# A change to a kernel

A Trainium2 kernel in raw Bass. Each change is traced through the code before it is run; then its result is given, and at the end why.

## The inputs

From the reference program:

~~~python
D_MODEL = 1024
BATCH = 1
SEQ = 256
DEPTH = 2
EPS = 1e-6
HEAD_DIM = 64
ROPE_THETA = 10000.0
BLOCK = 128
SWA_HEADS = 8
SWA_KV_HEADS = 2
SWA_WINDOW = BLOCK
DSA_HEADS = 8
DSA_KV_HEADS = 2
IDX_HEADS = 4
IDX_DIM = 64
DSA_TOPK = 256
RET_HEADS = 4
RET_KEY_DIM = 64
RET_VAL_DIM = 128
RET_CHUNK = 128
POOL_WINDOWS = (2, 4, 8, 16)
POOL_GROUP_DIM = 128
N_BRANCH = 4
BRANCH_WIDTH = 512
MEM_LEN = 256
X_HEADS = 4
X_HEAD_DIM = D_MODEL // X_HEADS
D_FF = (7 * D_MODEL) // 2
N_EXPERTS = 8
TOP_K = 2
IN_SIZES = (
    SWA_HEADS * HEAD_DIM, SWA_KV_HEADS * HEAD_DIM, SWA_KV_HEADS * HEAD_DIM,
    DSA_HEADS * HEAD_DIM, DSA_KV_HEADS * HEAD_DIM, DSA_KV_HEADS * HEAD_DIM,
    IDX_HEADS * IDX_DIM, IDX_DIM, IDX_HEADS,
    RET_HEADS * RET_KEY_DIM, RET_HEADS * RET_KEY_DIM, RET_HEADS * RET_VAL_DIM, RET_HEADS * RET_VAL_DIM,
    len(POOL_WINDOWS) * POOL_GROUP_DIM,
    N_BRANCH * D_MODEL,
)
D_IN = sum(IN_SIZES)
kernel_name = "hybrid_gated_parallel_mixer_block"
def setup_inputs(seed: int = 0) -> dict:
    key = jax.random.key(seed)
    ks = jax.random.split(key, 24)
    f32 = jnp.float32
    n_dense = (DEPTH + 1) // 2
    n_moe = DEPTH // 2
    n_pool = len(POOL_WINDOWS)
    xw = X_HEADS * X_HEAD_DIM
    def dense(k, shape, fan_in):
        return jax.random.normal(k, shape, f32) * (fan_in ** -0.5)
    def gain(k, shape, scale=0.02):
        return 1.0 + scale * jax.random.normal(k, shape, f32)
    return {
        "x": jax.random.normal(ks[0], (BATCH, SEQ, D_MODEL), f32),
        "mem": jax.random.normal(ks[1], (BATCH, MEM_LEN, D_MODEL), f32),
        "positions": jnp.arange(SEQ, dtype=jnp.int32)[None, :]
        + jax.random.randint(ks[2], (BATCH, 1), 0, 1024, dtype=jnp.int32),
        "norm_mix": gain(ks[3], (DEPTH, D_MODEL)),
        "w_in": dense(ks[4], (DEPTH, D_MODEL, D_IN), D_MODEL),
        "attn_sink": 0.5 * jax.random.normal(ks[5], (DEPTH, SWA_HEADS), f32),
        "w_branch": dense(ks[6], (DEPTH, N_BRANCH, BRANCH_WIDTH, D_MODEL), BRANCH_WIDTH),
        "w_out": dense(ks[7], (DEPTH, D_MODEL, D_MODEL), D_MODEL),
        "pool_w": dense(ks[8], (DEPTH, n_pool, POOL_GROUP_DIM, POOL_GROUP_DIM), POOL_GROUP_DIM),
        "pool_scale": gain(ks[9], (DEPTH, n_pool * POOL_GROUP_DIM), 0.1),
        "norm_cross": gain(ks[10], (DEPTH, D_MODEL)),
        "norm_mem": gain(ks[11], (DEPTH, D_MODEL)),
        "w_xq": dense(ks[12], (DEPTH, D_MODEL, xw), D_MODEL),
        "w_xkv": dense(ks[13], (DEPTH, D_MODEL, 2 * xw), D_MODEL),
        "w_xo": dense(ks[14], (DEPTH, xw, D_MODEL), xw),
        "norm_ffn": gain(ks[15], (DEPTH, D_MODEL)),
        "dense_w_gu": dense(ks[16], (n_dense, D_MODEL, 2 * D_FF), D_MODEL),
        "dense_w_down": dense(ks[17], (n_dense, D_FF, D_MODEL), D_FF),
        "router_w": dense(ks[18], (n_moe, D_MODEL, N_EXPERTS), D_MODEL),
        "moe_w_gu": dense(ks[19], (n_moe, N_EXPERTS, D_MODEL, 2 * D_FF), D_MODEL),
        "moe_w_down": dense(ks[20], (n_moe, N_EXPERTS, D_FF, D_MODEL), D_FF),
        "norm_final": gain(ks[21], (D_MODEL,)),
    }
def setup_inputs(seed=0):
    import zlib
    import numpy as np
    out = dict(_drawn_inputs(seed))
    spreads = {}
    factors = {'attn_sink': 4.372, 'norm_cross': 2.667, 'norm_final': 2.747}
    for name, (base, spread) in spreads.items():
        noise = np.random.default_rng([zlib.crc32(name.encode()), seed]).standard_normal(out[name].shape)
        drawn = base * np.exp(spread * noise) if base else spread * noise
        out[name] = __import__('jax').numpy.asarray(drawn.astype(out[name].dtype))
    for name, factor in factors.items():
        out[name] = (out[name] * factor).astype(out[name].dtype)
    return out
~~~

## The kernel

This version passes the check below. Parts that the changes do not touch are left out, as marked.

~~~python
import math
from contextlib import ExitStack
import numpy as np
import concourse.bass as bass
from concourse import mybir
F32 = mybir.dt.float32
F32R = mybir.dt.float32r
I32 = mybir.dt.int32
U32 = mybir.dt.uint32
ALU = mybir.AluOpType
ACT = mybir.ActivationFunctionType
AX = mybir.AxisListType
P = 128
# ... lines 14 to 29 left out
SLOTS = 6
CYCLE = 6
LEAD = 5
# ... lines 33 to 35 left out
UNIT = 512
XUNITS = 4
XW = [1024, 1024, 1024, 512]
# ... lines 39 to 47 left out
        for half in range(2):
# ... lines 49 to 69 left out
        self.sem, self.steps = sem, list(steps)
# ... lines 71 to 95 left out
def build(nc, x_in, mem_in, positions, norm_mix, w_in, attn_sink, w_branch, w_out, pool_w, pool_scale,
# ... lines 97 to 107 left out
    CH = {c.name: c for c in CHUNKS}
# ... lines 109 to 120 left out
    with ctx:
# ... lines 122 to 127 left out
        def sem(name):
            return ctx.enter_context(nc.semaphore(name))
# ... lines 130 to 134 left out
        raw, low_in_place = sb_shared("raw", [P, SLOTS, 4, UNIT], "low_in_place", [P, SLOTS, 4, UNIT])
        w_hi = sb("w_hi", [P, SLOTS, 4, UNIT], F32R)
# ... lines 137 to 164 left out
        eps_sb = sb("eps_sb", [P, 1])
# ... lines 166 to 182 left out
        rrt = sb("rrt", [P, NT, 4])
# ... lines 184 to 215 left out
        final_gain = raw[:, SLOTS - 1, 0:2, :].rearrange("p a n -> p (a n)")
# ... lines 217 to 233 left out
        gain_rows = area_b[0:72, 1024:1024 + P]
# ... lines 235 to 238 left out
        red2 = view(area_b, 256, NT, 32)
        over = view(area_b, 320, NT, 32)
        inv_freq = view(area_b, 384, 32)
        bank = [ctx.enter_context(nc.psum_tensor(f"bank{i}", [P, 512], F32)) for i in range(8)]
        def acc(c, t):
# ... lines 244 to 251 stand in the diff
        final_landed = sem("final_landed")
        stored = sem("stored")
        raw_landed = [sem(f"raw_landed{i}") for i in range(SLOTS)]
        kv_landed = [sem(f"kv_landed{i}") for i in range(2)]
        hi_done = sem("hi_done")
        lo_done = sem("lo_done")
        block_used = sem("block_used")
# ... lines 259 to 262 left out
        consts_ready = sem("consts_ready")
# ... lines 264 to 334 left out
        def number(b):
            return b[0] * CYCLE + b[1]
# ... lines 337 to 361 left out
        def chunk_source(name, i, layer):
            rows = slice(i * 512, (i + 1) * 512)
            def w1(a, lo, n):
                return a[layer, rows, lo:lo + n].rearrange("(k p) n -> p k n", p=P)
            if name == "kv":
                return w1(w_in, 512, 256)
            if name == "kv second":
                return w1(w_in, 1280, 256)
            starts = {"pu": (3396, 512), "idx": (1536, 324), "bq": (768, 512), "aq": (0, 512), "rqk": (1860, 512),
                      "rv": (2372, 512), "rg": (2884, 512)}
            if name in starts:
                return w1(w_in, *starts[name])
            if name.startswith("gate"):
                branch, half = "ABCD".index(name[4]), int(name[5])
                return w1(w_in, 3908 + branch * 1024 + half * 512, 512)
            if name.startswith("up"):
                branch, half = "ABCD".index(name[2]), int(name[3])
                return w_branch[layer, branch, :, half * 512:(half + 1) * 512].rearrange("(k p) n -> p k n", p=P)
            lo = int(name[-1]) * 512
            return w1({"out": w_out, "xkv": w_xkv, "xq": w_xq, "xo": w_xo}[name[:-1]], lo, 512)
# ... lines 382 to 385 left out
        def down_source(w, e, unit, half):
            return w[bass.ds(e, 1), bass.ds(unit * UNIT, UNIT), half * 512:(half + 1) * 512].rearrange(
                "a (k p) n -> p (a k) n", p=P)
        def expert_source(e, o):
            which, v, i = JOB[o]
            if which == "d":
                row = v * XW[0] + i * 2 * P
                return moe_w_down[0, bass.ds(e, 1), row:row + 2 * P, :].rearrange("a (k p) n -> p (a k) n", p=P)
# ... lines 394 to 410 left out
        def used_at(b):
            return number(b) + (1 + SLOTS)
# ... lines 413 to 429 left out
        def f32_of(ap):
            return ap.bitcast(F32)
        @block.sync
        def _(sp):
            def start(dst, src, landed=inputs_landed):
                sp.dma_start(dst, src).then_inc(landed, 16)
            def load_block(b, src, width=UNIT):
                sp.wait_ge(block_used, number(b) + 1)
                sp.dma_start(raw[:, slot(b), :, 0:width], src).then_inc(raw_landed[slot(b)], 16)
            def load_expert(e, o, base, after_use=False):
                b = (base, o)
                if after_use:
                    sp.wait_ge(block_used, number(b) + 1)
                else:
                    sp.wait_ge(lo_done, number(b) + 1)
                sp.dma_start(expert_raw(b).rearrange("p (k n) -> p k n", n=XW[JOB[o][1]] if JOB[o][0] != "d" else D),
                             expert_source(e, o)).then_inc(raw_landed[slot(b)], 16)
            def load_planned(n):
                layer, c, i = PLANNED[n]
                if layer == "dense":
                    which, u, j = c
                    if which == "d":
                        load_block((0, n), down_source(dense_w_down, 0, u, j))
                    else:
                        load_block((0, n), gu_source(dense_w_gu, 0, u, "gu".index(which), j))
                elif c.name == "kv":
                    load_block((0, n), chunk_source("kv", i, layer), 256)
# ... lines 457 to 469 stand in the diff
            load_planned(2)
            load_planned(3)
            start(tok[:, :, :], mem_in[0].rearrange("(t p) d -> p t d", p=P), mem_landed)
            start(rw[:, :, :], router_w[0].rearrange("(k p) e -> p k e", p=P))
            start(sink_sb[:, :, :], attn_sink.rearrange("(a l) h -> a l h", a=1).broadcast_to([P, DEPTH, 8]))
            start(pw[:, :, :], pool_w[0].rearrange("g c d -> c g d"), pool_w_landed)
            for n in range(4, LAYER_BLOCKS):
                load_planned(n)
            start(pw[:, :, :], pool_w[1].rearrange("g c d -> c g d"), pool_w_landed)
            for n in range(LAYER_BLOCKS, LAYER_BLOCKS + MIX_BLOCKS):
                load_planned(n)
# ... lines 481 to 483 left out
            for o in range(len(JOB)):
                load_expert(0, o, job_base(0), o < SLOTS)
# ... lines 486 to 503 left out
            for o in range(LEAD):
                sp.wait_ge(lo_done, number((job_base(n_more + E), o)) + 1)
                sp.sem_inc(raw_landed[o], 16)
            sp.wait_ge(lo_done, number((job_base(n_more + E), SLOTS - 1)) + 1)
# ... lines 508 to 514 left out
        def _(gp):
# ... lines 516 to 522 left out
            step(gp.memset(eps_sb[:, :], EPS))
# ... lines 524 to 527 left out
            gp.sem_inc(consts_ready, 1)
# ... lines 529 to 533 left out
            gp.sem_inc(consts_ready, 1)
# ... lines 535 to 561 left out
            gp.affine_select(out=mask_a[:, :], in_=mask_c[:, :], compare_op=ALU.is_ge, fill=NEG, base=-1,
                             pattern=[[1, T]], channel_multiplier=-1).then_inc(consts_ready, 1)
            def shape_decay():
# ... lines 565 to 569 left out
                gp.tensor_scalar(decay[:, :, :], decay[:, :, :], 0.125, None, ALU.mult).then_inc(consts_ready, 1)
# ... lines 571 to 600 left out
            gp.affine_select(out=triu, in_=ones, compare_op=ALU.is_gt, fill=0.0, base=0,
                             pattern=[[1, P]], channel_multiplier=-1).then_inc(consts_ready, 1)
# ... lines 603 to 630 left out
        def _(act):
            def hi(b, width=UNIT):
                act.wait_ge(raw_landed[slot(b)], landed_at(b))
                act.wait_ge(block_used, number(b) + 1)
                act.activation(w_hi[:, slot(b), :, 0:width], raw[:, slot(b), :, 0:width], ACT.Copy).then_inc(hi_done, 1)
            def expert_hi_of(b):
                act.wait_ge(raw_landed[slot(b)], landed_at(b))
                act.wait_ge(block_used, number(b) + 1)
                act.activation(expert_hi(b), expert_raw(b), ACT.Copy).then_inc(hi_done, 1)
            def hi_planned(n):
                if n >= len(PLANNED):
                    expert_hi_of((EXPERTS_BASE, n - len(PLANNED)))
                    return
                layer, c, i = PLANNED[n]
                if layer == "dense":
                    hi((0, n))
                    return
                if c.name == "kv":
                    act.wait_ge(kv_landed[i], (layer + 1) * 16)
                hi((0, n), c.n)
            def square_sum(src, junk, own, turn, step):
                act.activation(junk[:, 0, :], src[:, 0, :], ACT.Square, accum_out=ss[:, 0:1]).then_inc(own.sem, 1)
                act.wait_ge(own.sem, own.at(turn, step))
            def root_of_mean(own, other, turn, step):
                act.wait_ge(other.sem, other.at(turn, step))
                act.activation(rt[:, :], ss[:, :], ACT.Sqrt, bias=eps_sb[:, 0:1], scale=1.0 / D).then_inc(own.sem, 1)
# ... lines 657 to 672 left out
            def split_rows(layer, name, dst, t):
                act.wait_ge(small_full.sem, full_at(layer, name))
                act.activation(dst[:, :, t * P:(t + 1) * P],
                                         small(layer, name)[:, :].rearrange("p (k n) -> p k n", k=4), ACT.Copy).then_inc(act_hi.sem, 1)
            def split_pair(layer, name, dst, q):
                act.wait_ge(small_full.sem, full_at(layer, name))
                act.activation(dst[:, 0, 2 * q:2 * q + 2, :],
                                         small(layer, name)[:, :].rearrange("p (k n) -> p k n", k=2), ACT.Copy).then_inc(act_hi.sem, 1)
# ... lines 681 to 684 left out
            def copy_small(layer, name, dst, n):
                act.wait_ge(small_full.sem, full_at(layer, name))
                src = small(layer, name)[:, 0:n * P].rearrange("p (k n) -> p k n", k=n)
                act.activation(dst, src, ACT.Copy).then_inc(bank_sem(layer, name), 1)
            def evac(layer, c, dst, rs, func=ACT.Copy):
                act.wait_ge(block_used, chunk_at(layer, c.name))
# ... lines 691 to 725 left out
            def retention_sums(layer):
# ... lines 727 to 733 left out
                act.activation(rrt[:, :, :], rss[:, :, :], ACT.Sqrt, bias=eps_sb[:, 0:1], scale=1.0 / P).then_inc(ret_act.sem, 1)
# ... lines 735 to 745 left out
            def queries(layer, q):
                act.wait_ge(small_full.sem, full_at(layer, f"xq{q}"))
                act.activation(qT_x[:, 2 * q:2 * q + 2, :],
                               small(layer, f"xq{q}")[:, :].rearrange("p (k n) -> p k n", k=2), ACT.Copy).then_inc(bank_sem(layer, f"xq{q}"), 1)
            def first_layer_extras(name, i):
                if (name, i) == ("pu", 0):
                    act.wait_ge(consts_ready, 2)
# ... lines 753 to 755 left out
                elif (name, i) == ("pu", 1):
                    for q in range(4):
                        act.wait_ge(small_full.sem, full_at(0, f"w{q}"))
                        act.activation(memT[:, 2 * q:2 * q + 2, :], small(0, f"w{q}")[:, :].rearrange("p (k n) -> p k n", k=2),
                                       ACT.Copy).then_inc(bank_sem(0, f"w{q}"), 1)
# ... lines 761 to 768 left out
            def work(layer, name, i):
# ... lines 770 to 778 left out
                elif at == ("idx", 1):
                    if layer == 0:
                        act.wait_ge(trig_step, TRIG_SINES)
                    for j in range(2):
                        act.wait_ge(small_full.sem, full_at(layer, f"pool{j}"))
                        (act.activation(pooled_t[:, 2 * j:2 * j + 2, :],
                                               small(layer, f"pool{j}")[:, :].rearrange("p (g n) -> p g n", g=2), ACT.Copy)).then_inc(bank_sem(layer, f"pool{j}"), 1)
# ... lines 786 to 842 left out
                elif at == ("upA1", 0):
                    act.wait_ge(block_used, chunk_at(layer, "upA1"))
# ... lines 845 to 849 left out
                elif at == ("upB1", 0):
                    act.wait_ge(block_used, chunk_at(layer, "upB1"))
# ... lines 852 to 902 left out
            def router_rows(name, q):
                act.wait_ge(small_full.sem, full_at(1, name))
                for i, k in enumerate((2 * q, 2 * q + 1)):
                    ins = act.activation(feed_t[:, k, :], small(1, name)[:, i * T:(i + 1) * T], ACT.Copy,
                                         scale=gain_at(1, "ffn", k))
                ins.then_inc(bank_sem(1, name), 1)
            def dense_work(which, u, i):
# ... lines 910 to 913 left out
                if which == "g" and i == 1:
# ... lines 915 to 918 left out
                    act.wait_ge(block_used, used_at(dense_block("g", u, 1)))
# ... lines 920 to 929 left out
            def hidden_turned(u, first):
                act.wait_ge(dense_tr.sem, dense_tr.at(u, "tr"))
                for t in range(NT):
                    src = bank[first + t][:, :].rearrange("p (k n) -> p k n", k=4)
                    ins = act.activation(hidden_t(0, u)[:, :, t * P:(t + 1) * P], src, ACT.Copy)
                ins.then_inc(dense_hi.sem, 1)
            def expert_work(j, o, first):
                which, v, i = JOB[o]
                turn = j * XUNITS + v
                if which == "g" and last_piece(v, i):
                    act.wait_ge(block_used, used_at((job_base(j), o)))
# ... lines 941 to 947 left out
                elif first and (which, v, i) == ("d", 0, 1):
                    act.wait_ge(tables_full, 1)
                    act.activation(last_pick_t, bank[4][:, P:P + T].rearrange("p (t n) -> p t n", t=NT), ACT.Copy).then_inc(last_pick_turned, 1)
# ... lines 951 to 954 left out
                elif (which, v, i) == ("d", XUNITS - 1, 1):
                    gathered(j + 1, 1)
                    act.wait_ge(block_used, used_at((job_base(j), o)))
# ... lines 958 to 960 left out
                    act.activation(y_sb[:, 0:512], bank[6][:, :], ACT.Copy, scale=gate_now[:, 0:1])
                    act.activation(y_sb[:, 512:1024], bank[7][:, :], ACT.Copy, scale=gate_now[:, 0:1]).then_inc(y_copied.sem, 1)
            def expert_turned(turn, v):
                act.wait_ge(ffn_tr.sem, ffn_tr.at(turn, "tr"))
                for h in range(XW[v] // 512):
                    ins = act.activation(expert_hid_t(0, v)[:, 4 * h:4 * h + 4, :],
                                         bank[4 + h][:, :].rearrange("p (k n) -> p k n", k=4), ACT.Copy)
                ins.then_inc(ffn_hi.sem, 1)
            def gathered(j, i):
                act.wait_ge(gather_full.sem, gather_full.at(j, ("low", "high")[i]))
                for k in range(4):
                    ins = act.activation(stat0[:, 0, 4 * i + k, 0:P], bank[4 + i][:, k * P:(k + 1) * P], ACT.Copy,
                                         scale=gain_at(1, "ffn", 4 * i + k))
                ins.then_inc(gather_hi.sem, 1)
            def expert_job(j, first):
                for o in range(len(JOB)):
                    expert_work(j, o, first)
                    if first and JOB[o] == ("g", 0, 1):
# ... lines 979 to 993 stand in the diff
                    if layer == 0:
                        first_layer_extras(c.name, i)
                    if (layer, c.name, i) != (DEPTH - 1, "xo1", 1):
                        hi_planned(layer * LAYER_BLOCKS + c.numbers[i] + LEAD)
                if layer == 0:
                    for n, step in enumerate(DENSE):
                        dense_work(*step)
                        hi_planned(MIX_BLOCKS + n + LEAD)
            act.wait_ge(norm_dve.sem, norm_dve.at(1, "ffn inv"))
            act.activation(tok[:, 0, :], x[:, 0, :], ACT.Copy, scale=rs_ffn[:, 0:1])
            act.activation(tok[:, 1, :], x[:, 1, :], ACT.Copy, scale=rs_ffn[:, 1:2]).then_inc(tokens_act, 1)
            hi_planned(len(PLANNED) - 1 + LEAD)
# ... lines 1006 to 1016 left out
            act.activation(rt[:, :], ss[:, :], ACT.Sqrt, bias=eps_sb[:, 0:1], scale=1.0 / D).then_inc(ends_act.sem, 1)
        @block.vector
        def _(dve):
            def lo(b, width=UNIT):
                dve.wait_ge(hi_done, number(b) + 1)
                dve.tensor_tensor(in_place_lo(b)[:, :, 0:width], raw[:, slot(b), :, 0:width],
                                  f32_of(w_hi[:, slot(b), :, 0:width]), ALU.subtract).then_inc(lo_done, 1)
            def lo_planned(n):
                if n >= len(PLANNED):
                    return
                layer, c, i = PLANNED[n]
                lo((0, n), UNIT if layer == "dense" else c.n)
# ... lines 1029 to 1031 left out
            def expert_lo(b):
                dve.wait_ge(hi_done, number(b) + 1)
                dve.wait_ge(block_used, number(b) + (1 + SLOTS - EXPERT_LO))
                dve.tensor_tensor(expert_low(b), expert_raw(b), f32_of(expert_hi(b)), ALU.subtract).then_inc(lo_done, 1)
            def scale_of_rows(src, junk, rs, own, other, turn, pre):
                dve.scalar_tensor_tensor(out=junk[:, 1, :], in0=src[:, 1, :], scalar=1.0, in1=src[:, 1, :],
# ... lines 1038 to 1046 left out
            def angles():
                dve.wait_ge(inputs_landed, 3 * 16)
                dve.wait_ge(consts_ready, 2)
# ... lines 1050 to 1066 left out
            def split_gain(layer, name, dst, kind, q):
                dve.wait_ge(act_hi.sem, act_hi.at(layer, name))
                for i, k in enumerate((2 * q, 2 * q + 1)):
                    ins = dve.scalar_tensor_tensor(out=dst[:, 1, k, :], in0=small(layer, name)[:, i * T:(i + 1) * T],
                                                   scalar=gain_at(layer, kind, k), in1=f32_of(dst[:, 0, k, :]),
                                                   op0=ALU.mult, op1=ALU.subtract)
# ... lines 1073 to 1081 left out
            def split_rows(layer, name, k0, t):
                dve.wait_ge(act_hi.sem, act_hi.at(layer, name))
                cols = slice(t * P, (t + 1) * P)
                (dve.tensor_tensor(stat1[:, 1, k0:k0 + 4, cols],
                                          small(layer, name)[:, :].rearrange("p (k n) -> p k n", k=4),
                                          f32_of(stat1[:, 0, k0:k0 + 4, cols]), ALU.subtract)).then_inc(bank_sem(layer, name), 1)
            def split_pair(layer, name, dst, q):
                dve.wait_ge(act_hi.sem, act_hi.at(layer, name))
                (dve.tensor_tensor(dst[:, 1, 2 * q:2 * q + 2, :],
                                          small(layer, name)[:, :].rearrange("p (k n) -> p k n", k=2),
                                          f32_of(dst[:, 0, 2 * q:2 * q + 2, :]), ALU.subtract)).then_inc(bank_sem(layer, name), 1)
# ... lines 1093 to 1099 left out
            def rotate(layer, name):
                c = CH[name]
                n = ROPE_CHUNKS.index(name)
                dve.wait_ge(block_used, chunk_at(layer, name))
                if layer == 0 and n == 0:
                    dve.wait_ge(trig_step, TRIG_SINES)
                for t in range(NT):
                    if n:
                        dve.wait_ge(rope_add.sem, rope_add.at(layer, f"{ROPE_CHUNKS[n - 1]}{t}"))
                    src, scale = acc(c, t), rs_mix[:, t:t + 1]
# ... lines 1110 to 1162 left out
            def soft_start(layer, g):
# ... lines 1164 to 1188 left out
                if g[0] == "a":
# ... lines 1190 to 1193 left out
                    dve.tensor_tensor(sds[:, :], sink_sb[:, layer, :], sm[:, :], ALU.subtract).then_inc(sig.sem, 1)
# ... lines 1195 to 1215 left out
            def retention_decayed(layer):
                if layer == 0:
                    dve.wait_ge(consts_ready, 4)
# ... lines 1219 to 1223 left out
            def retention_normed(layer):
                dve.wait_ge(ret_act.sem, ret_act.at(layer, "root"))
                dve.reciprocal(rrs[:, :, :], rrt[:, :, :]).then_inc(ret_dve.sem, 1)
                dve.wait_ge(ret_dve.sem, ret_dve.at(layer, "inv"))
                dve.wait_ge(acc_free[CH["rg"].parity].sem, acc_free[CH["rg"].parity].at(layer, "rg"))
                for t in range(NT):
                    for h in range(4):
                        cols = slice(h * P, (h + 1) * P)
# ... lines 1232 to 1235 left out
            def gated(layer, name):
                branch, half, c = name[2], int(name[3]), CH[name]
                cols = slice(half * 512, (half + 1) * 512)
                dve.wait_ge(acc_free[CH[f"gate{branch}{half}"].parity].sem, acc_free[CH[f"gate{branch}{half}"].parity].at(layer, f"gate{branch}{half}"))
                dve.wait_ge(block_used, chunk_at(layer, name))
# ... lines 1241 to 1245 left out
                if branch != "D":
                    dve.tensor_tensor(merged[:, :, cols], merged[:, :, cols], gate[:, :, :], ALU.add).then_inc(up_added.sem, 1)
            def residual(layer, name):
                c, half = CH[name], int(name[-1])
                if (layer, name) != (DEPTH - 1, "xo1"):
                    dve.wait_ge(block_used, chunk_at(layer, name))
                for t in range(NT):
                    if (layer, name, t) == (DEPTH - 1, "xo1", 0):
                        dve.wait_ge(first_rows, 1)
                    elif (layer, name, t) == (DEPTH - 1, "xo1", 1):
                        dve.wait_ge(block_used, chunk_at(layer, name))
# ... lines 1257 to 1286 left out
            def work_of(layer, name, i):
# ... lines 1288 to 1307 left out
                elif at == ("aq", 0):
                    if layer == 0:
                        dve.wait_ge(consts_ready, 3)
# ... lines 1311 to 1435 left out
            def hidden_split(u, first):
                dve.wait_ge(dense_hi.sem, dense_hi.at(u, "hi"))
                for t in range(NT):
                    cols = slice(t * P, (t + 1) * P)
                    src = bank[first + t][:, :].rearrange("p (k n) -> p k n", k=4)
                    ins = dve.tensor_tensor(hidden_t(1, u)[:, :, cols], src, f32_of(hidden_t(0, u)[:, :, cols]), ALU.subtract)
                ins.then_inc(dense_lo.sem, 1)
            def dense_work(which, u, i):
# ... lines 1444 to 1450 left out
                if which == "u" and i == 1:
                    dve.wait_ge(dense_silu.sem, dense_silu.at(u, "silu"))
                    dve.wait_ge(block_used, used_at(dense_block("u", u, 1)))
# ... lines 1454 to 1459 left out
                if which == "d":
# ... lines 1461 to 1465 left out
                    dve.wait_ge(block_used, used_at(dense_block("d", u, i)))
# ... lines 1467 to 1470 left out
            def expert_work(j, o, first):
                which, v, i = JOB[o]
                turn = j * XUNITS + v
                if which == "u" and last_piece(v, i):
                    dve.wait_ge(ffn_silu.sem, ffn_silu.at(turn, "silu"))
                    dve.wait_ge(block_used, used_at((job_base(j), o)))
# ... lines 1477 to 1514 left out
            def gathered(j, i):
                dve.wait_ge(gather_hi.sem, gather_hi.at(j, ("low", "high")[i]))
                for k in range(4):
                    kt = 4 * i + k
# ... lines 1519 to 1534 left out
            row, last_at, last_job = rt_area[:, 252:256].rearrange("p (t k) -> p t k", t=NT), rt_area[:, 256:258], rt_area[:, 258:259]
            def route():
                made[0] = 0
                dve.wait_ge(route_full, 1)
                dve.wait_ge(consts_ready, 5)
# ... lines 1540 to 1570 left out
            def route_overfull():
# ... lines 1572 to 1575 left out
                step(dve.tensor_tensor(earlier, incl, over_e, ALU.subtract))
# ... lines 1577 to 1592 left out
            def route_jobs():
                step(dve.tensor_scalar(spill, place, float(P), None, ALU.is_ge))
                step(dve.scalar_tensor_tensor(out=place, in0=spill, scalar=-float(P), in1=place, op0=ALU.mult, op1=ALU.add))
                step(dve.scalar_tensor_tensor(out=extra, in0=extra, scalar=float(E), in1=expert, op0=ALU.add, op1=ALU.subtract))
# ... lines 1597 to 1600 left out
                step(dve.scalar_tensor_tensor(out=row, in0=the_job, scalar=float(P), in1=place, op0=ALU.mult, op1=ALU.add))
                step(dve.scalar_tensor_tensor(out=row, in0=row, scalar=float(P), in1=other, op0=ALU.add, op1=ALU.mult))
                step(dve.tensor_copy(token_row[:, :].rearrange("p (t k) -> p t k", t=NT), row))
# ... lines 1604 to 1637 left out
                        routing_left(o)
                    expert_lo((job_base(j), o + LOW_LEAD))
            dve.sem_inc(lo_done, SLOTS)
            dve.wait_ge(setup_full, 1)
            dve.tensor_copy(gains[:, :], bank[0][:, 0:72]).then_inc(setup_free, 1)
# ... lines 1643 to 1652 stand in the diff
                    work_of(layer, c.name, i)
                    lo_planned(layer * LAYER_BLOCKS + c.numbers[i] + LEAD)
                    if (layer, c.name, i) != (DEPTH - 1, "xo1", 1):
                        first_expert_lows(layer * LAYER_BLOCKS + c.numbers[i])
                if layer == 0:
                    for n, step_ in enumerate(DENSE):
                        dense_work(*step_)
                        lo_planned(MIX_BLOCKS + n + LEAD)
# ... lines 1661 to 1684 left out
        def _(pe):
            def product(dst, stationary, k, cols, b, low, kt, n, start, stop):
                x_hi, x_lo = stationary[:, 0, k, cols], stationary[:, 1, k, cols]
                wh, wl = w_hi[:, slot(b), kt, 0:n], low[:, kt, 0:n]
                pe.matmul(dst, x_hi, wh, start=start, stop=False)
# ... lines 1690 to 1705 stand in the diff
                    before = SMALL[layer][i - 4]
                    pe.wait_ge(bank_sem(layer, before), emptied_at(layer, before))
                return small(layer, name)
            def emptied(layer, name):
                pe.wait_ge(bank_sem(layer, name), emptied_at(layer, name))
            def released(layer, name):
                pe.wait_ge(acc_sem(CH[name]), released_at(layer, CH[name]))
            def transposes(layer, name, tiles):
                b = opened(layer, name)
                for i, src in enumerate(tiles):
                    ins = pe.transpose(b[:, i * P:(i + 1) * P], src, ident[:, :])
                ins.then_inc(small_full.sem, 1)
            def rows_t(layer, name, src, q):
                transposes(layer, name, [src[:, t, k * P:(k + 1) * P] for k in (2 * q, 2 * q + 1) for t in range(NT)])
            def scores_of(layer, g):
# ... lines 1721 to 1723 left out
                for i in range(0, banks, 2):
                    pair = [opened(layer, f"s_{g}_{i + r}") for r in range(2)]
                    for j in range(hn):
                        for r, b in enumerate(pair):
                            h = first_head(g, i + r) + j
                            rows = slice(r * 64, r * 64 + 64)
# ... lines 1730 to 1740 left out
            def outs_of(layer, g):
                t, which = int(g[1]), (0 if g[0] == "a" else 1)
                b = opened(layer, f"o_{g}")
                for i in range(max(0, 2 * (t + 1) - 4), 2 * (t + 1)):
                    emptied(layer, f"p_{g}_{i}")
# ... lines 1746 to 1750 left out
            def index_logits(layer, t):
                nk = P * (t + 1)
                pair = [opened(layer, name) for name in (("lg1a", "lg1b") if t else ("lg0a", "lg0b"))]
                for j in range(2):
                    for i, b in enumerate(pair):
                        rows = slice(i * 64, i * 64 + 64)
# ... lines 1757 to 1767 left out
            def pooled(layer):
                released(layer, "pu")
                if layer == 0:
                    pe.wait_ge(consts_ready, 3)
                for i in range(2):
                    b = opened(layer, f"pool{i}")
                    for j in range(2):
                        g, at = 2 * i + j, j * T
                        cols = slice(g * P, (g + 1) * P)
                        pe.matmul(b[:, at:at + P], pu_rv[:, 0, cols], pool_m0[:, g, 0:P], start=True, stop=True)
                        pe.matmul(b[:, at + P:at + T], pu_rv[:, 1, cols], pool_m1[:, g, :], start=True, stop=False)
                        ins = pe.matmul(b[:, at + P:at + P + 16], pu_rv[:, 0, cols], pool_m0[:, g, P:144],
                                        start=False, stop=True)
                    ins.then_inc(small_full.sem, 1)
            def pool_mixed(layer):
                pe.wait_ge(pool_w_landed, (layer + 1) * 16)
                for i in range(2):
                    b = opened(layer, f"pooly{i}")
                    emptied(layer, f"pool{i}")
# ... lines 1787 to 1802 left out
            def retention_outs(layer):
                released(layer, "rv")
                for t in range(NT):
                    b = opened(layer, f"ro{t}")
                    for h in range(4):
                        if t == 0:
                            emptied(layer, f"st{h}")
                        cols = slice(h * P, (h + 1) * P)
# ... lines 1811 to 1850 left out
            def mix_rows(half):
                pe.wait_ge(dense_acc.sem, dense_acc.at(UNITS - 1, f"half{half}"))
# ... lines 1853 to 1867 left out
            def after(layer, name, i):
# ... lines 1869 to 1906 left out
                elif at == ("upD1", 0):
                    outs_of(layer, "a1")
                    emptied(layer, "ro0")
                    emptied(layer, "ro1")
# ... lines 1911 to 1913 left out
                elif at == ("gateC0", 1):
                    emptied(layer, "o_a1")
# ... lines 1916 to 1926 left out
                elif at == ("gateA1", 1):
                    emptied(layer, "o_b1")
# ... lines 1929 to 1953 left out
                elif at == ("xq1", 1):
                    for name in ("xk0", "xk1", "xq0", "xq1"):
                        emptied(layer, name)
# ... lines 1957 to 1961 left out
                elif at == ("xkv2", 1):
                    cross_probs(layer, 0)
                    for name in ("xk2", "xk3", "xq2", "xq3"):
                        emptied(layer, name)
# ... lines 1966 to 1970 left out
            def router_products(half):
                if half == 0:
                    pe.wait_ge(inputs_landed, 3 * 16)
                    pe.wait_ge(consts_ready, 5)
                for k in range(4 * half, 4 * half + 4):
                    if k % 2 == 0:
                        emptied(1, f"f{k // 2}")
                    for t in range(NT):
                        ins = pe.matmul(bank[t][:, 0:8], feed_t[:, k, t * P:(t + 1) * P], rw[:, k, :],
                                        start=(k == 0), stop=(k == KD - 1))
                if half:
                    ins.then_inc(route_full, 1)
            def ready(layer, name, i):
# ... lines 1984 to 1989 stand in the diff
                    pe.wait_ge(mem_split.sem, mem_split.at(layer, "high" if i else "low"))
            def stationary_of(name):
                if name.startswith("up"):
                    return stat1, (0 if name[2] in "DA" else 4)
                if name.startswith("xkv") or name.startswith("xo"):
# ... lines 1995 to 2017 left out
            def dense_unit_block(which, u, i):
                b = dense_block(which, u, i)
                if which == "d":
                    if i == 0:
                        pe.wait_ge(dense_lo.sem, dense_lo.at(u, "lo"))
                    if u:
                        pe.wait_ge(dense_acc.sem, dense_acc.at(u - 1, f"half{i}"))
# ... lines 2025 to 2032 left out
                if u == 0 and which == "g":
                    emptied(0, "f3" if i else "f1")
# ... lines 2035 to 2041 left out
            def expert_products(b, dsts, stationary, k0, cols, ktiles, first, last):
                wh, wl = expert_hi(b), expert_low(b)
                for k in range(ktiles):
                    x_hi, x_lo = stationary[:, 0, k0 + k, cols], stationary[:, 1, k0 + k, cols]
                    for h, dst in enumerate(dsts):
                        at = slice((k * len(dsts) + h) * 512, (k * len(dsts) + h) * 512 + 512)
# ... lines 2048 to 2051 left out
                ins.then_inc(block_used, 1)
            def expert_block(j, o, first):
# ... lines 2054 to 2068 left out
                pe.wait_ge(lo_done, number(b) + (1 + SLOTS))
                if which == "d":
                    expert_products(b, [bank[6], bank[7]], stat1, 2 * i, slice((v % 2) * P, (v % 2) * P + P),
                                    2, v == 0 and i == 0, v == XUNITS - 1 and last_piece(v, i))
                else:
                    two, ktiles = 2 * "gu".index(which), KD // pieces(v)
                    expert_products(b, [bank[two + h] for h in range(XW[v] // 512)], stat0, ktiles * i, slice(0, P),
# ... lines 2076 to 2099 left out
            def gather(i):
                for k in range(4):
                    kt = 4 * i + k
                    for t in range(NT):
                        ins = pe.matmul(bank[4 + i][:, k * P:(k + 1) * P], tok[:, t, kt * P:(kt + 1) * P],
                                        pick[:, t, :], start=(t == 0), stop=(t == NT - 1))
                ins.then_inc(gather_full.sem, 1)
            def turn_gathered(i):
                for k in range(4):
                    kt = 4 * i + k
                    ins = pe.transpose(bank[4 + i][:, k * P:(k + 1) * P], got[:, kt * P:(kt + 1) * P], ident[:, :])
# ... lines 2111 to 2119 left out
            def scatter(t, first):
                for half in range(2):
                    ins = pe.matmul(bank[first + half][:, :], last_pick_t[:, t, :], y_sb[:, half * 512:(half + 1) * 512],
                                    start=True, stop=True)
                ins.then_inc(scatter_full, 1)
            def expert_job(j, first):
                for o in range(len(JOB)):
                    expert_block(j, o, first)
                    expert_after(j, o, first)
            pe.sem_inc(block_used, SLOTS)
# ... lines 2130 to 2137 stand in the diff
                for c, i in ORDER:
                    mix_block(layer, c, i)
                if layer == 0:
                    for step in DENSE:
                        dense_unit_block(*step)
            member = rt_area[:, 96:112].rearrange("p (t e) -> p t e", t=NT)
# ... lines 2144 to 2162 left out
_INS = ["x", "mem", "positions", "norm_mix", "w_in", "attn_sink", "w_branch", "w_out", "pool_w", "pool_scale",
        "norm_cross", "norm_mem", "w_xq", "w_xkv", "w_xo", "norm_ffn", "dense_w_gu", "dense_w_down", "router_w",
# ... lines 2165 to 2180 left out
~~~

## The check

Each version is built for the chip and then run in the instruction-level simulator with its race detector on. The run must end, and the outputs must be finite and agree with the reference within bounds. A version can fail by a data race, a semaphore race, a deadlock, NaN or inf, wrong values, a read of memory that it has not written, or a refusal by the build. The simulator fills memory that was never written with NaN and refuses most reads of bytes that still belong to an earlier tile.

## Change 1, to the kernel above

~~~diff
--- before.py
+++ after.py
@@ -244,8 +244,11 @@
             return bank[2 * c.parity + t]
         def small(layer, name):
             return bank[4 + small_bank[layer][name]]
-        x_landed = sem("x_landed")
+        x_landed = [sem(f"x_landed{half}") for half in range(2)]
         gains_landed = sem("gains_landed")
+        first_landed = sem("first_landed")
+        first_hi = sem("first_hi")
+        first_lo = sem("first_lo")
         mem_landed = sem("mem_landed")
         inputs_landed = sem("inputs_landed")
         pool_w_landed = sem("pool_w_landed")
@@ -457,13 +460,12 @@
                     sp.dma_start(raw[:, n % SLOTS, :, 256:512], chunk_source("kv second", i, layer)).then_inc(kv_landed[i], 16)
                 else:
                     load_block((0, n), chunk_source(c.name, i, layer), c.n)
-            start(x[:, :, :], x_in[0].rearrange("(t p) d -> p t d", p=P), x_landed)
-            start(gain_rows[0:16, :], norm_mix.rearrange("l (k p) -> (l k) p", p=P), gains_landed)
-            start(gain_rows[16:32, :], norm_cross.rearrange("l (k p) -> (l k) p", p=P), gains_landed)
-            start(gain_rows[32:48, :], norm_mem.rearrange("l (k p) -> (l k) p", p=P), gains_landed)
-            start(gain_rows[48:64, :], norm_ffn.rearrange("l (k p) -> (l k) p", p=P), gains_landed)
-            start(gain_rows[64:72, :], pool_scale.rearrange("l (k p) -> (l k) p", p=P), gains_landed)
-            load_planned(0)
+            for half in range(2):
+                cols = slice(half * 512, (half + 1) * 512)
+                start(x[:, :, cols], x_in[0, :, cols].rearrange("(t p) d -> p t d", p=P), x_landed[half])
+            first_block = chunk_source("pu", 0, 0)
+            start(raw[:, 0, 0:2, :], first_block[:, 0:2, :], first_landed)
+            start(raw[:, 0, 2:4, :], first_block[:, 2:4, :], raw_landed[0])
             load_planned(1)
             sp.dma_start(pos_i[:, :], positions[0].rearrange("(t p) -> p t", p=P),
                          allow_slow_non_contiguous=True).then_inc(inputs_landed, 16)
@@ -979,15 +981,27 @@
                         act.wait_ge(route_dve, ROUTE_DIFF)
                         act.activation(rt_exp, rt_diff, ACT.Exp).then_inc(route_act, 1)
                     expert_hi_of((job_base(j), o + LEAD))
+            def first_block_hi():
+                act.wait_ge(first_landed, 16)
+                act.wait_ge(block_used, 1)
+                for kt in range(4):
+                    if kt == 2:
+                        act.wait_ge(raw_landed[0], 16)
+                    ins = act.activation(w_hi[:, 0, kt, :], raw[:, 0, kt, :], ACT.Copy)
+                    ins.then_inc(hi_done if kt == 3 else first_hi, 1)
+            for row, src, n in ((0, norm_mix, 16), (16, norm_cross, 16), (32, norm_mem, 16), (48, norm_ffn, 16), (64, pool_scale, 8)):
+                act.dma_start(gain_rows[row:row + n, :], src.rearrange("l (k p) -> (l k) p", p=P)).then_inc(gains_landed, 16)
+            act.wait_ge(consts_ready, 1)
+            act.activation(rrt[:, 0, 0:1], eps_sb[:, :], ACT.Copy)
             act.wait_ge(setup_free, 1)
             split_gain(0, "h0", stat0, "mix", 0)
             split_gain(0, "h1", stat0, "mix", 1)
-            hi_planned(0)
+            first_block_hi()
+            hi_planned(1)
             split_gain(0, "h2", stat0, "mix", 2)
             split_gain(0, "h3", stat0, "mix", 3)
-            for n in range(1, LEAD):
+            for n in range(2, LEAD):
                 hi_planned(n)
-            act.wait_ge(consts_ready, 1)
             for layer in range(DEPTH):
                 for c, i in ORDER:
                     work(layer, c.name, i)
@@ -1643,10 +1657,14 @@
             dve.wait_ge(setup_free, 1)
             split_gain(0, "h0", stat0, "mix", 0)
             split_gain(0, "h1", stat0, "mix", 1)
-            lo_planned(0)
+            for kt in range(4):
+                dve.wait_ge(hi_done if kt == 3 else first_hi, 1 if kt == 3 else kt + 1)
+                ins = dve.tensor_tensor(low_in_place[:, 0, kt, :], raw[:, 0, kt, :], f32_of(w_hi[:, 0, kt, :]), ALU.subtract)
+                ins.then_inc(lo_done if kt == 3 else first_lo, 1)
+            lo_planned(1)
             split_gain(0, "h2", stat0, "mix", 2)
             split_gain(0, "h3", stat0, "mix", 3)
-            for n in range(1, LEAD):
+            for n in range(2, LEAD):
                 lo_planned(n)
             for layer in range(DEPTH):
                 for c, i in ORDER:
@@ -1690,16 +1708,27 @@
                 pe.matmul(dst, x_hi, wl, start=False, stop=False)
                 return pe.matmul(dst, x_lo, wh, start=False, stop=stop)
             def consume(b, stationary, k0, dsts, n, first, last, low=in_place_lo, between=None, signal_rows=False):
-                pe.wait_ge(lo_done, number(b) + (1 + SLOTS))
+                opening = number(b) == 0
+                if not opening:
+                    pe.wait_ge(lo_done, number(b) + (1 + SLOTS))
                 for t, dst in enumerate(dsts):
                     if t and between is not None:
                         between()
                     for kt in range(4):
+                        if opening and t == 0:
+                            opening_piece(kt)
                         ins = product(dst[:, 0:n], stationary, k0 + kt, slice(t * P, (t + 1) * P), b, low(b), kt, n,
                                       first and kt == 0, last and kt == 3)
                     if t == 0 and signal_rows:
                         ins.then_inc(first_rows, 1)
                 ins.then_inc(block_used, 1)
+            def opening_piece(kt):
+                if kt % 2 == 0:
+                    emptied(0, f"h{kt // 2}")
+                if kt < 3:
+                    pe.wait_ge(first_lo, kt + 1)
+                else:
+                    pe.wait_ge(lo_done, 1 + SLOTS)
             def opened(layer, name):
                 i = SMALL[layer].index(name)
                 if i >= 4:
@@ -1984,6 +2013,8 @@
                 needs = {("pu", 0): "h1", ("pu", 1): "h3", ("upD0", 0): "pooly1", ("upC0", 0): "tC1", ("upA0", 0): "tA1",
                          ("upB0", 0): "tB1", ("out0", 0): "m1", ("out0", 1): "m3", ("xq0", 0): "c1", ("xq0", 1): "c3",
                          ("xo0", 0): "xt1", ("xo0", 1): "xt3"}
+                if (layer, name, i) == (0, "pu", 0):
+                    return
                 if (name, i) in needs:
                     emptied(layer, needs[name, i])
                 elif name == "xkv0":
@@ -2130,8 +2161,8 @@
             pe.wait_ge(consts_ready, 1)
             pe.wait_ge(gains_landed, 5 * 16)
             pe.transpose(bank[0][:, 0:72], gain_rows[0:72, :], ident[0:72, 0:72]).then_inc(setup_full, 1)
-            pe.wait_ge(x_landed, 16)
             for q in range(4):
+                pe.wait_ge(x_landed[q // 2], 16)
                 rows_t(0, f"h{q}", x, q)
             pe.wait_ge(setup_free, 1)
             for layer in range(DEPTH):
~~~

### Trace

1. Hunks in order.
   - Semaphores: `x_landed` becomes a list of two; `first_landed`, `first_hi` and `first_lo` are new.
   - SP: `x` loads as two column halves. The five gain loads leave this queue. `load_planned(0)` becomes two DMAs into `raw[:, 0, 0:2]` and `raw[:, 0, 2:4]`.
   - ACT: five gain DMAs are issued; the `consts_ready` wait moves up; a Copy writes `rrt[:, 0, 0:1]`; block 0 is rounded in four pieces; block 1 moves before `h2`/`h3`.
   - DVE: block 0 lows are made in four pieces, and block 1 moves up.
   - PE `consume`: block 0 waits per `kt`, through `opening_piece`.
   - PE `ready`: early return for `(0, "pu", 0)`.
   - PE start: `x_landed[q // 2]` is waited on inside the loop over `q`.

2. x halves. `rows_t` takes `k in (2 * q, 2 * q + 1)`. For q=0 and 1, k is 0..3, columns 0..511, which is half 0; for q=2 and 3, k is 4..7, columns 512..1023, half 1. `q // 2` gives 0,0,1,1, so each wait covers its reads. Each semaphore has one DMA of 16, so no mixed counts arise. Does any other reader of `x` get ahead of half 1? ACT reaches `work(0, ...)` only after `split_gain(0, "h3", ...)`, and DVE's `split_gain` for h3 waits on `act_hi`. Both trace back to the h3 transpose, which follows `x_landed[1]`. Any other use of the old `x_landed` would lie in an unprinted line; none is printed.

3. Gain loads from ACT. `gain_rows[row:row + n, :]` covers rows 0-16, 16-32, 32-48, 48-64 and 64-72: the same five pieces. Five DMAs share `gains_landed`, but PE waits for `5 * 16`, the total, so no partial count can satisfy it; the Trainium skill's page on DMA says intermediate values tell nothing and the full count means landed. A plain DMA from ACT is HWDGE, legal on that page. The loop variables `row`, `src` and `n` are locals of the ACT function; the printed helpers have their own `src` and `n`.

4. Warm-up Copy. `act.activation(rrt[:, 0, 0:1], eps_sb[:, :], ACT.Copy)`: output [P,1], input [P,1], both SBUF. `eps_sb` is written by `step(gp.memset(eps_sb[:, :], EPS))` before the first `gp.sem_inc(consts_ready, 1)`, and the wait for 1 stands directly in front. The body of `step` is not printed, but the old wait of the same value guarded the same constant for Sqrt.
   Does it clash with the later `rrt` write? That one is also ACT, and DVE reads `rrt` only after `ret_act` "root". Between them, ACT waits on many semaphores that DVE and PE raised in answer to later ACT instructions: for example `work` for later chunks waits on `block_used`, which follows DVE lows, which follow `hi_done`. ScalarE is strict FIFO according to the skill's TensorE page, so the older write is done by then. Nothing else reads that cell.
   Can waiting earlier on `consts_ready` close a cycle? ACT formerly waited first on `setup_free`, which depends on PE passing `pe.wait_ge(consts_ready, 1)`, so GpSimd's first increment already preceded any ACT progress. No cycle.

5. Block 0 load. The source is `chunk_source("pu", 0, 0)`, 512 columns from 3396, [p, 4, 512]; slices 0:2 and 2:4 fill slot 0. Is block 0 pu piece 0? `PLANNED` is not printed, but `needs` maps ("pu", 0) to h1 and ("pu", 1) to h3 in the order in which ACT and DVE split them, and the old code made block 0 right after h1. That fits.
   The removed `sp.wait_ge(block_used, 1)` was met by `pe.sem_inc(block_used, SLOTS)`; slot 0 has no previous user, so the DMA needs none. `raw_landed[0]` still gets exactly 16 for this turn, so block 6, the next in slot 0, still sees 32.

6. ACT pieces. kt=0 and 1 read `raw` k 0,1 after `first_landed` 16; kt=2 waits for `raw_landed[0]` 16 before k 2,3. Increments: `first_hi` 1, 2, 3, then `hi_done` 1 at kt=3. `hi_done` thus rises once for block 0, and `hi_planned(1)` makes it 2, matching `number(b) + 1`.

7. DVE pieces. kt=0,1,2 wait for `first_hi` 1,2,3; kt=3 waits for `hi_done` 1. Each reads `raw` k and writes `low_in_place` k in the same bytes, elementwise at equal index. Could it overwrite what ACT still reads? ACT's piece kt has completed by then, and the other pieces are disjoint slices. The second DMA touches k 2,3 only, which DVE reaches through ACT's landed wait. Increments: `first_lo` 1,2,3, then `lo_done`, which goes from 6 (`dve.sem_inc(lo_done, SLOTS)`) to 7. Then `lo_planned(1)` waits for `hi_done` 2 and gives 8. Counts agree.

8. PE. `number(b) == 0` holds for b=(0,0) alone. t=0: kt=0 waits h0 emptied and `first_lo` 1; kt=1 `first_lo` 2; kt=2 h1 emptied and `first_lo` 3; kt=3 `lo_done` 7. Stationary tiles 0,1 come from h0 and 2,3 from h1, as `split_gain` uses k = 2q, 2q+1. t=1 needs nothing more. Does the early return in `ready` drop another wait? The printed alternatives are the `needs` branch and `elif name == "xkv0"`; only the h1 wait goes, and `opening_piece` restores it. The `start` flag remains at kt=0 for each `dst`, so the bits are cleared once per accumulator bank. Bank 0 is safe: `pe.wait_ge(setup_free, 1)` stands before the layers.
   Each of the three new semaphores has one producer, in order, and no clear among the printed lines.

9. Deadlock of the new order. ACT: h0, h1, block 0, block 1, h2, h3, blocks 2-4. DVE follows the same order. Block 1 needs only `raw_landed[1]` and `block_used` 2, met by the initial 6. PE has issued all four h transposes before block 0, in banks that need no emptying (index below 4), so h2 and h3 never wait for block 0. The loop resumes at block 5 with `LEAD` 5. No cycle.

10. Slot 0 reuse. Block 6 loads at `block_used` 7, after PE's last product of block 0, which follows every DVE, ACT and DMA access of that slot. This closes.

11. Weighing. No counter or slice disagrees. The riskiest access is the in-place low of `raw[:, 0, kt, :]` while the second half may still be landing; `act.wait_ge(raw_landed[0], 16)` before ACT's kt=2, chained through `first_hi`, closes it. What is left is unprinted use of the changed names. The forecast is a pass.

Verdict before the run: it passes the check (chance of passing: 88 in 100).

### Result

The version passed the check. It also gave the right result on a Trainium2 chip.

## Why change 1 passed

A near version failed with a semaphore race:

~~~text
SemaphoreRace: PE (I-5277) waits for semaphore $100 x_landed >= 16, which can be met by SP (I-52) (incremented it to 16) and also by SP (I-53) (incremented it to 32): on hardware the wait may pass after either.
~~~

From that version to this one:

~~~diff
--- before.py
+++ after.py
@@ -245,5 +245,5 @@
         def small(layer, name):
             return bank[4 + small_bank[layer][name]]
-        x_landed = sem("x_landed")
+        x_landed = [sem(f"x_landed{half}") for half in range(2)]
         gains_landed = sem("gains_landed")
         first_landed = sem("first_landed")
@@ -463,5 +463,5 @@
             for half in range(2):
                 cols = slice(half * 512, (half + 1) * 512)
-                start(x[:, :, cols], x_in[0, :, cols].rearrange("(t p) d -> p t d", p=P), x_landed)
+                start(x[:, :, cols], x_in[0, :, cols].rearrange("(t p) d -> p t d", p=P), x_landed[half])
             first_block = chunk_source("pu", 0, 0)
             start(raw[:, 0, 0:2, :], first_block[:, 0:2, :], first_landed)
@@ -2163,5 +2163,5 @@
             pe.transpose(bank[0][:, 0:72], gain_rows[0:72, :], ident[0:72, 0:72]).then_inc(setup_full, 1)
             for q in range(4):
-                pe.wait_ge(x_landed, 16 * (q // 2 + 1))
+                pe.wait_ge(x_landed[q // 2], 16)
                 rows_t(0, f"h{q}", x, q)
             pe.wait_ge(setup_free, 1)
~~~

The easiest place to break was the split load of `x`. Two DMAs now fill its column halves, and PE should start transposing the first half before the second has landed. `pe.wait_ge(x_landed[q // 2], 16)` keeps this right: q = 0 and 1 read k = 0..3, columns 0 to 511, and q = 2 and 3 read columns 512 to 1023. Each half has its own semaphore with one increment of 16, so the wait can be met by one DMA only.

The near version put both DMAs on one `x_landed` and waited `16 * (q // 2 + 1)`. Its message says that the wait for 16 by PE (I-5277) can be met by SP (I-52) or by SP (I-53). Those are likely the two half loads, since they are the DMAs that increment `x_landed`.

The deciding rule is in the message, and the DMA page of the Trainium skill agrees: with two DMAs in flight on one semaphore, the later one's early engine completions can fill the count. There, h0 could be transposed from columns not yet landed. `first_landed` and `raw_landed[0]` separate the two halves of block 0 in the same way.

The trace in hindsight. The forecast was right. Step 2 decided it: the halves match `q // 2`, and "each semaphore has one DMA of 16, so no mixed counts arise". The near version's message bears on exactly that point. Step 11 instead named the in-place low of `raw[:, 0, kt, :]` as the riskiest access; its chain through `first_hi` does hold.

Recounted: `gains_landed` reaches 80 and is waited at 80; `lo_done` goes 6, 7, 8; block 6 waits for `block_used` 7; `raw_landed[0]` reaches 16 after block 0.

Step 4 rested on the unprinted body of `step`, step 5 on the unprinted `PLANNED`, and step 2 left unprinted readers of `x_landed` open. The pass settles these for the simulator; the correct chip run is separate evidence.

To carry over. When one load is split into two DMAs so that a consumer can start on the first part, check that each part has its own semaphore, that the consumer waits for the full total, or that the second part's increment is ordered after the first part's or after the consumer's wait; otherwise a partial count on a shared semaphore does not say which part landed.
